# A change to a kernel

A Trainium2 kernel in Tile. Each change is traced through the code before it is run; then its result is given, and at the end why.

## The inputs

From the reference program:

~~~python
D_MODEL = 1024
BATCH = 1
SEQ = 1024
DEPTH = 1
GRID_W = 64
CTX_LEN = 256
N_DIR = 2
DN_HEADS = 4
DN_HEAD_DIM = 128
DN_WIDTH = DN_HEADS * DN_HEAD_DIM
DN_CHUNK = 64
SHORT_CONV = 3
S5_WIDTH = 512
S5_GROUP = 16
S5_GROUPS = S5_WIDTH // S5_GROUP
S5_STATE = 64
D_FF = 2816
FFN_CONV = 3
N_BRANCH = 2
N_MOD = 6
RMS_EPS = 1e-6
L2_EPS = 1e-6
IN_SIZES = (DN_WIDTH, DN_WIDTH, DN_WIDTH, DN_WIDTH, N_DIR * DN_HEADS, N_DIR * DN_HEADS, S5_WIDTH, D_MODEL, D_MODEL)
IN_COLS = 4 * DN_WIDTH + 2 * N_DIR * DN_HEADS + S5_WIDTH + N_BRANCH * D_MODEL
kernel_name = "hybrid_gdn_s5_convffn_block"
~~~

The reference program's inputs, by name, type and shape:

~~~text
x: float32 [1, 1024, 1024]
c: float32 [1, 1024]
ctx: float32 [1, 256, 1024]
c_ctx: float32 [1024]
w_ada: float32 [1, 1024, 6144]
b_ada: float32 [1, 6144]
norm1_w: float32 [1, 1024]
w_in: float32 [1, 1024, 4624]
dn_conv_w: float32 [1, 3, 1536]
dn_a_log: float32 [1, 2, 4]
dn_dt_bias: float32 [1, 2, 4]
dn_norm_w: float32 [1, 128]
w_a_out: float32 [1, 512, 1024]
s5_a_re: float32 [1, 2, 32, 64]
s5_a_im: float32 [1, 2, 32, 64]
s5_log_step: float32 [1, 2, 32]
s5_b_re: float32 [1, 2, 32, 64, 16]
s5_b_im: float32 [1, 2, 32, 64, 16]
s5_c_re: float32 [1, 2, 32, 16, 64]
s5_c_im: float32 [1, 2, 32, 16, 64]
s5_d: float32 [1, 512]
w_glu: float32 [1, 512, 1024]
b_glu: float32 [1, 1024]
w_b_out: float32 [1, 512, 1024]
w_o: float32 [1, 1024, 1024]
norm2_w: float32 [1, 1024]
w_up: float32 [1, 1024, 5632]
ffn_conv_w: float32 [1, 3, 3, 5632]
w_down: float32 [1, 2816, 1024]
norm_f_w: float32 [1024]
~~~

## The kernel

This version passes the check below. Parts that the changes do not touch are left out, as marked.

~~~python
from contextlib import ExitStack
import concourse.bass as bass
import concourse.tile as tile
from concourse import mybir
F32 = mybir.dt.float32
F32R = mybir.dt.float32r
F16 = mybir.dt.float16
BF16 = mybir.dt.bfloat16
AF = mybir.ActivationFunctionType
OP = mybir.AluOpType
PSUM = bass.MemoryType.PSUM
DRAM = bass.MemoryType.DRAM
D = 1024
T = 1024
TC = 256
TA = T + TC
KT = D // 128
# ... lines 18 to 27 left out
class Banks:
    def __init__(self, pool, bufs):
        self.pool, self.bufs = pool, bufs
    def tile(self, shape, dt, tag, name):
        return self.pool.tile(shape, dt, tag=tag, name=name, bufs=self.bufs[tag])
class Kernel:
    def __init__(self, tc, ins, out, stack):
        self.tc, self.nc, self.ins, self.out, self.es = tc, tc.nc, ins, out, stack
        self.dbg = {}
        self.flip = 0
    def pool(self, name, bufs=1, **kw):
        return self.es.enter_context(self.tc.tile_pool(name=name, bufs=bufs, **kw))
# ... lines 40 to 42 left out
    def copy(self, out, in_):
        self.flip ^= 1
        if self.flip:
            self.nc.scalar.copy(out, in_)
        else:
            self.nc.vector.tensor_copy(out, in_)
# ... lines 49 to 51 left out
    def rsqrt(self, pool, out, in_, mul, add, name):
        n = in_.shape[1]
        t = pool.tile([128, n], F32, name=name)
        self.nc.gpsimd.tensor_scalar(out=t, in0=in_, scalar1=mul, scalar2=add, op0=OP.mult, op1=OP.add)
        self.nc.gpsimd.tensor_tensor(out=out, in0=t, in1=self.mhalf[:, :n], op=OP.pow)
    def consts(self):
# ... lines 58 to 65 left out
        self.ones = c.tile([128, 128], F32, name="ones")
        nc.vector.memset(self.ones, 1.0)
# ... lines 68 to 71 left out
        at = 0
# ... lines 73 to 75 left out
        tp = ps.tile([128, 512], F32, tag="tp", name="rc_ps")
# ... lines 77 to 80 left out
    def startup(self, p, s5):
        nc, ins, ps = self.nc, self.ins, self.ps
        b_ada = ins["b_ada"].rearrange("o (r p) -> (o r) p", p=128)
        colA = self.rows_to_cols(p, ps, [
# ... lines 85 to 87 left out
            b_ada[0:16, :]], "colA")
        th = p.tile([128, 16], F32, name="th")
        nc.scalar.activation(th, colA[:, 0:16], AF.Tanh, scale=0.5)
        nc.vector.tensor_scalar(out=th, in0=th, scalar1=0.5, scalar2=0.5, op0=OP.mult, op1=OP.add)
        self.sT = self.cpool.tile([128, KT, 2], F32, name="sT")
        for r in range(2):
            nc.vector.tensor_mul(self.sT[:, :, r], th[:, r * 8:r * 8 + 8], colA[:, r * 8:r * 8 + 8])
        mods = [ps.tile([128, 512], F32, tag=("big" if i < 2 else "dl"), name="mods") for i in range(4)]
        xnT = p.tile([128, KT, TA], F32, name="xnT")
# ... lines 97 to 99 left out
        with self.tc.tile_pool(name="p0t", bufs=1, reuse_waits="tile") as tmp:
            todo = [(h, k) for h in range(2) for k in range(KT)]
            for i in range(NCH):
                src = ins["x"][0, i * 128:(i + 1) * 128, :] if i < 8 else ins["ctx"][0, (i - 8) * 128:(i - 7) * 128, :]
                xt = tmp.tile([128, D], F32, name="xt", bufs=3)
                nc.sync.dma_start(xt, src)
                sq = tmp.tile([128, D], BF16, name="sq")
                nc.scalar.activation(sq, xt, AF.Square, accum_out=ss[:, i:i + 1])
                self.rsqrt(p, rs[:, i:i + 1], ss[:, i:i + 1], 1.0 / D, EPS, "rst")
                nc.vector.tensor_scalar_mul(xt, xt, rs[:, i:i + 1])
                for g in range(2):
                    tp = ps.tile([128, 4, 128], F32, tag="tp", name="xtp")
                    for k in range(4):
                        self.transpose(tp[:, k, :], xt[:, (g * 4 + k) * 128:(g * 4 + k + 1) * 128])
                    self.copy(xnT[:, g * 4:g * 4 + 4, i * 128:(i + 1) * 128], tp)
                if i == 3:
                    next(s5)
                for h, k in todo[(8 * i) // 5:(8 * i + 8) // 5]:
                    wa = tmp.tile([128, D], F32, name="wa", bufs=4)
                    nc.sync.dma_start(wa, ins["w_ada"][0, k * 128:(k + 1) * 128, h * D:(h + 1) * D])
                    for b in range(2):
                        nc.tensor.matmul(mods[2 * h + b][:2, :], lhsT=self.sT[:, k, :], rhs=wa[:, b * 512:(b + 1) * 512],
                                         start=(k == 0), stop=(k == KT - 1))
        mcp = ps.tile([128, 16, 2], F32, tag="tp", name="mcp")
        for b in range(4):
            mrow = p.tile([2, 512], F32, name="mrow")
            self.copy(mrow, mods[b][:2, :])
            for i in range(4):
                self.transpose(mcp[:, 4 * b + i, :], mrow[:, i * 128:(i + 1) * 128])
        modc = p.tile([128, 16, 2], F32, name="modc")
        nc.vector.tensor_add(modc, mcp, colA[:, 24:40, None].to_broadcast([128, 16, 2]))
        am = p.tile([128, 8, 2], F32, name="am")
        nc.vector.scalar_tensor_tensor(out=am, in0=modc[:, 8:16, :], scalar=1.0,
                                       in1=colA[:, 16:24, None].to_broadcast([128, 8, 2]),
                                       op0=OP.add, op1=OP.mult)
        return xnT, am, modc
    def modulate(self, p, xnT, am, modc):
        nc = self.nc
        hp = self.es_hl.enter_context(self.tc.tile_pool(name="hl", bufs=1, side="right", reuse_waits="tile"))
        self.hl = [hp.tile([128, KT, T], F32R, name="hl_hi"), hp.tile([128, KT, T], F32R, name="hl_lo")]
        hp = self.es_hc.enter_context(self.tc.tile_pool(name="hc", bufs=1, side="right", reuse_waits="tile"))
        self.hc = [hp.tile([128, KT, TC], F32R, name="hc_hi"), hp.tile([128, KT, TC], F32R, name="hc_lo")]
        for r, (h, a, b) in enumerate(((self.hl, 0, T), (self.hc, T, TA))):
            for k in range(KT):
                x = xnT[:, k, a:b]
                am_, md = am[:, k, r:r + 1], modc[:, k, r:r + 1]
                nc.scalar.activation(h[0][:, k, :], x, AF.Identity, scale=am_, bias=md)
                nc.vector.tensor_scalar(out=x, in0=x, scalar1=am_, scalar2=md, op0=OP.mult, op1=OP.add)
# ... lines 148 to 152 left out
    def late_cols(self, p):
        ins = self.ins
        b_ada = ins["b_ada"].rearrange("o (r p) -> (o r) p", p=128)
        self.colB = self.rows_to_cols(p, self.ps, [
            ins["dn_conv_w"].rearrange("o t (r p) -> (o t r) p", p=128),
            ins["dn_norm_w"],
            ins["norm2_w"].rearrange("o (r p) -> (o r) p", p=128),
            b_ada[16:40, :],
            ins["b_glu"].rearrange("o (r p) -> (o r) p", p=128)], "colB")
        self.dnw = self.colB[:, 36:37]
    def w_tile(self, src, kt, split_scale=None):
        nc = self.nc
        m = src.shape[1]
        raw = self.wp.tile([128, KT, 128], F32, name="w_raw", bufs=2)
        nc.sync.dma_start(raw[:, :kt, :m], src.rearrange("(k p) m -> p k m", p=128))
        hi = self.wp.tile([128, KT, 128], F32R, name="w_hi", bufs=2)
        lo = self.wp.tile([128, KT, 128], F32R, name="w_lo", bufs=2)
        nc.scalar.copy(hi[:, :kt, :m], raw[:, :kt, :m])
        nc.gpsimd.tensor_sub(lo[:, :kt, :m], raw[:, :kt, :m], r32(hi[:, :kt, :m]))
        return hi, lo
    def gemm3(self, out, w, h, kt, m=128, sl=slice(None)):
        nc = self.nc
        n = 0
        for k in range(kt):
            for a, b in ((0, 0), (0, 1), (1, 0)):
                nc.tensor.matmul(out, lhsT=w[a][:, k, :m], rhs=h[b][:, k, sl], start=(n == 0), stop=(n == 3 * kt - 1))
                n += 1
    def proj(self, col, m=128, ctx=True):
        w = self.w_tile(self.ins["w_in"][0, :, col:col + m], KT)
        units = [(self.hl, slice(0, 512), 512), (self.hl, slice(512, 1024), 512)]
        if ctx:
            units.append((self.hc, slice(0, 256), 256))
        for i, (h, sl, n) in enumerate(units):
            ps = self.ps.tile([128, 512], F32, tag="big", name="pj")
            self.gemm3(ps[:m, :n], w, h, KT, m, sl)
            yield i, ps[:m, :n]
    def cmul(self, e, outr, outi, ar, ai, br, bi, t):
        e1, e2 = e
        e1.tensor_mul(t[0], ar, br)
        e2.tensor_mul(t[1], ai, bi)
        e1.tensor_mul(t[2], ar, bi)
        e2.tensor_mul(t[3], ai, br)
        e1.tensor_sub(outr, t[0], t[1])
        e2.tensor_add(outi, t[2], t[3])
    def s5_setup(self, sp, tmp):
        nc, ins, ps = self.nc, self.ins, self.ps
# ... lines 199 to 206 left out
        ap = ps.tile([128, 512], F32, tag="dl", name="a_ps")
# ... lines 208 to 213 left out
        def exp(x):
# ... lines 215 to 217 left out
            v.tensor_scalar(out=k, in0=x, scalar1=1.4426950408889634, scalar2=12582912.0, op0=OP.mult, op1=OP.add)
            v.tensor_scalar_add(k, k, -12582912.0)
            v.scalar_tensor_tensor(out=r, in0=k, scalar=-0.693359375, in1=x, op0=OP.mult, op1=OP.add)
            v.scalar_tensor_tensor(out=r, in0=k, scalar=2.12194440e-4, in1=r, op0=OP.mult, op1=OP.add)
            horner(q, r, [1 / 40320.0, 1 / 5040.0, 1 / 720.0, 1 / 120.0, 1 / 24.0, 1 / 6.0, 0.5, 1.0])
            v.tensor_scalar(out=b, in0=k, scalar1=8388608.0, scalar2=1065353216.0, op0=OP.mult, op1=OP.add)
            v.scalar_tensor_tensor(out=x, in0=q, scalar=1.0, in1=b.bitcast(F32), op0=OP.add, op1=OP.mult)
        def horner(out, x, coef):
            v.tensor_scalar_mul(out, x, coef[0])
            for k in coef[1:]:
                v.scalar_tensor_tensor(out=out, in0=out, scalar=k, in1=x, op0=OP.add, op1=OP.mult)
# ... lines 229 to 233 left out
        def reduce(x):
            k = t("red")
            v.tensor_scalar(out=k, in0=x, scalar1=0.15915494309189535, scalar2=12582912.0, op0=OP.mult, op1=OP.add)
            v.tensor_scalar_add(k, k, -12582912.0)
            for c in TWO_PI_PARTS:
                v.scalar_tensor_tensor(out=x, in0=k, scalar=-c, in1=x, op0=OP.mult, op1=OP.add)
# ... lines 240 to 246 left out
        v.scalar_tensor_tensor(out=s, in0=s, scalar=1.0, in1=ph, op0=OP.add, op1=OP.mult)
        horner(c, y, [1 / 87178291200.0, -1 / 479001600.0, 1 / 3628800.0, -1 / 40320.0, 1 / 720.0, -1 / 24.0, 0.5])
        v.tensor_scalar(out=c, in0=c, scalar1=-1.0, scalar2=1.0, op0=OP.mult, op1=OP.add)
# ... lines 250 to 258 left out
        v.scalar_tensor_tensor(out=em, in0=em, scalar=1.0, in1=pl, op0=OP.add, op1=OP.mult)
# ... lines 260 to 288 left out
        for _ in range(3):
            v.scalar_tensor_tensor(out=em, in0=em, scalar=2.0, in1=em, op0=OP.add, op1=OP.mult)
# ... lines 291 to 319 left out
        for i in range(2):
            bp = ps.tile([128, 16, G], F32, tag="dl", name="b_ps")
# ... lines 322 to 325 left out
        for i in range(2):
            cp = ps.tile([128, 4, 128], F32, tag="dl", name="c_ps")
# ... lines 328 to 348 left out
        for i, x in enumerate((ar, ai)):
            w = self.s5_w[:, i]
            nc.scalar.copy(w[0:64], x[0:64])
            nc.scalar.copy(w[64:128, :, 0:16], x[64:128, :, 15::-1])
            nc.scalar.copy(w[64:128, :, 16:28], x[64:128, :, 27:15:-1])
        self.s5_ph = sp.tile([128, 2, G, 8], F32, name="s5_ph")
        pg = tmp.tile([128, 2, G, 8], F32, name="pg")
        for i, x in enumerate((pr, pi)):
            nc.scalar.copy(self.s5_ph[0:64, i], x[0:64, :, 1:9])
            nc.scalar.copy(self.s5_ph[64:128, i], x[64:128, :, 8:0:-1])
            nc.scalar.copy(pg[0:64, i], x[0:64, :, 7::-1])
            nc.scalar.copy(pg[64:128, i], x[64:128, :, 0:8])
        self.s5_pg = sp.tile([128, 2, G, 8], F32, name="s5_pg")
        self.cmul(vv, self.s5_pg[:, 0], self.s5_pg[:, 1], pg[:, 0], pg[:, 1], bc(wr[:, 0], 8), bc(wi[:, 0], 8), ts(G, 8))
    def s5_half(self, p, hb, uc, ux, ysb):
        nc, ps = self.nc, self.ps
        v, g_ = nc.vector, nc.gpsimd
        g0 = hb * 4
        gs = slice(g0, g0 + 4)
# ... lines 368 to 395 left out
        for i in range(2):
            tp = ps.tile([128, 4, 128], F32, tag="tp", name="g_ps")
            for k in range(4):
                self.transpose(tp[:, k, :], gg[:, i, k].rearrange("p j q -> p (j q)"))
            self.copy(gt[:, i], tp)
        u = p.tile([128, 4, 192], F32, name="s5u")
        for k in range(2):
            tp = ps.tile([128, 512], F32, tag="tp", name="u_ps")
# ... lines 404 to 408 left out
            nc.scalar.copy(u[:, 2 * k:2 * k + 2, 0:160], tv)
            nc.scalar.copy(u[:, 2 * k:2 * k + 2, 160:192], tv[:, :, 0:32])
# ... lines 411 to 414 left out
        ef = ps.tile([128, 512], F32, tag="dl", name="ef_ps")
        eb = ps.tile([128, 512], F32, tag="dl", name="eb_ps")
        for k in range(4):
            g = g0 + k
            for i in range(2):
                for rows, out, lo in ((slice(0, 64), ef, 0), (slice(64, 128), eb, 1)):
# ... lines 421 to 427 left out
        nc.scalar.copy(e_sb[:, :, 0:112], eb[0:16, :448].rearrange("p (g c) -> p g c", g=4))
        nc.scalar.copy(e_sb[:, :, 128:240], ef[0:16, :448].rearrange("p (g c) -> p g c", g=4))
        nc.scalar.copy(e_sb[:, :, 112:128], ef[0:16, 448:512].rearrange("p (g c) -> p g c", g=4))
# ... lines 431 to 436 left out
        for k in range(2):
            ks = slice(2 * k, 2 * k + 2)
            sp_ = []
            for i in range(2):
                s = ps.tile([128, 512], F32, tag="dl", name="s_ps")
# ... lines 442 to 456 left out
        for i in range(2):
            v.tensor_tensor_scan(out=zo[0:64, i, 2:770], data0=rf[0:64], data1=z[i][0:64], initial=0.0,
                                 op0=OP.mult, op1=OP.add)
            v.tensor_tensor_scan(out=zo[64:128, i, 767::-1], data0=rf[64:128, ::-1], data1=z[i][64:128, ::-1],
                                 initial=0.0, op0=OP.mult, op1=OP.add)
# ... lines 462 to 471 left out
        yp = ps.tile([128, 4, 128], F32, tag="dl", name="y_ps")
# ... lines 473 to 478 left out
        self.copy(ysb[:, :, (hb % 2) * 4:(hb % 2) * 4 + 4, :].rearrange("c i g q -> c g i q"),
                  yp.rearrange("c g (i q) -> c g i q", i=8))
    def u_proj(self, p, u_d):
        for ct in range(4):
            for i, pj in self.proj(C_U + ct * 128):
                n = pj.shape[1]
                t = p.tile([128, 512], F32, tag="gth", name="ust", bufs=2)
                self.copy(t[:, :n], pj)
                self.nc.sync.dma_start(u_d[ct][:, i * 512:i * 512 + n], t[:, :n])
    def s5(self, p, u_d, y_d):
        nc, ps = self.nc, self.ps
        for ct in range(4):
# ... lines 491 to 494 left out
            for k in range(2):
                for src, dst, n in ((ut[:, 0:T], uc, 128), (ut[:, T:TA], ux, 32)):
                    tp = ps.tile([128, 4, 128], F32, tag="tp", name="u1_ps")
                    for j in range(4):
                        self.transpose(tp[:n, j, :], src[:, 4 * k + j::8])
                    self.copy(dst[:, :, 4 * k:4 * k + 4, :].rearrange("c g j q -> c j g q"),
# ... lines 501 to 505 left out
            for k in range(2):
                tp = ps.tile([128, 4, 128], F32, tag="tp", name="y1_ps")
# ... lines 508 to 510 left out
                self.copy(yt[:, :, 4 * k:4 * k + 4].rearrange("p c i -> p i c"), tp)
            nc.sync.dma_start(y_d[ct], yt.rearrange("p c i -> p (c i)"))
    def gates(self, p, z_d, g7_d, g8_d):
        nc = self.nc
        for col, n, dst in ((C_G8, 8, g8_d), (C_G7, 8, g7_d), (C_Z, 4, z_d)):
            for ct in range(n):
                for i, pj in self.proj(col + ct * 128, ctx=False):
                    th = p.tile([128, 512], F32, tag="gth", name="gth", bufs=2)
                    nc.scalar.activation(th, pj, AF.Tanh, scale=0.5)
                    if dst is z_d:
                        nc.vector.scalar_tensor_tensor(out=th, in0=th, scalar=1.0, in1=pj, op0=OP.add, op1=OP.mult)
                    nc.sync.dma_start(dst[ct][:, i * 512:(i + 1) * 512], th)
    def decay_setup(self, tmp):
        nc, ins, ps = self.nc, self.ins, self.ps
# ... lines 525 to 527 left out
        for i, pj in self.proj(C_BA, 16):
            self.copy(bat[:, i * 512:i * 512 + pj.shape[1]], pj)
        bp = ps.tile([128, NCH, 16], F32, tag="tp", name="ba_ps")
# ... lines 531 to 552 left out
        for k in (15.0, 13.0, 11.0, 9.0, 7.0, 5.0, 3.0):
            v.scalar_tensor_tensor(out=e, in0=e, scalar=2.0 / k, in1=y, op0=OP.add, op1=OP.mult)
        v.scalar_tensor_tensor(out=e, in0=e, scalar=2.0, in1=s, op0=OP.add, op1=OP.mult)
        v.scalar_tensor_tensor(out=x, in0=x, scalar=0.0, in1=e, op0=OP.max, op1=OP.add)
# ... lines 557 to 565 left out
        dp = ps.tile([128, 3, NCH, 8], F32, tag="tp", name="dec_ps")
        for r in range(2):
            hs = slice(4 * r, 4 * r + 4)
            for k, m in enumerate(((self.m_le, self.m_gt, self.ones), (self.m_ge, self.m_lt, self.ones))[r]):
# ... lines 570 to 574 left out
    def qkv(self, cv, which):
        nc, ps = self.nc, self.ps
        v = nc.vector
        cw = self.colB
# ... lines 579 to 592 left out
        def project(n, what, h):
# ... lines 594 to 596 left out
            for i, pj in self.proj(col, ctx=what != "q"):
                at = TC + 3 + i * 512 if i < 2 else 1
                nc.scalar.copy(raw[:, at:at + pj.shape[1]], pj)
# ... lines 600 to 603 left out
            v.scalar_tensor_tensor(out=cc, in0=raw[:, o0:W - 2], scalar=cw[:, ci:ci + 1], in1=cc,
                                   op0=OP.mult, op1=OP.add)
            v.scalar_tensor_tensor(out=cc, in0=raw[:, o0 + 2:W], scalar=cw[:, 24 + ci:25 + ci], in1=cc,
                                   op0=OP.mult, op1=OP.add)
            for a, b in segs(what):
                nc.scalar.activation(raw[:, a + 1:b + 1], c[:, a:b], AF.Tanh, scale=0.5)
                v.scalar_tensor_tensor(out=c[:, a:b], in0=raw[:, a + 1:b + 1], scalar=1.0, in1=c[:, a:b],
                                       op0=OP.add, op1=OP.mult)
# ... lines 612 to 614 left out
        def tokens(what, h, c):
            out = []
            for c0, c1 in groups(what):
                m = c1 - c0
                tp = ps.tile([128, 4, 128], F32, tag="tp", name="kq_ps")
                for k in range(m):
                    t0 = (c0 + k) * 128 + (0 if c0 == 0 else 2)
                    self.transpose(tp[:, k, :], c[:, t0:t0 + 128])
                if what == "v":
                    nc.scalar.activation(self.vtok[:, c0:c1, h, :], tp[:, :m], AF.Copy, scale=0.5)
# ... lines 625 to 632 left out
                dst = self.ktok[:, c0:c1, h, :] if what == "k" else cv.tile([128, 4, 128], F32, name="qtok", bufs=2)
                v.tensor_mul(dst, tp[:, :m], rs[:, :m, None].to_broadcast([128, m, 128]))
                out.append(dst)
            return out
        def back(what, h, dsts):
            for (c0, c1), dst in zip(groups(what), dsts):
                dT = self.kT[:, h, c0:c1, :] if what == "k" else self.qT[:, h, c0 - NCX:c1 - NCX, :]
                tq = ps.tile([128, 4, 128], F32, tag="tp", name="kqT_ps")
                for k in range(c1 - c0):
                    self.transpose(tq[:, k, :], dst[:, k, :])
                self.copy(dT, tq[:, :c1 - c0])
# ... lines 644 to 652 left out
        nc, ins = self.nc, self.ins
# ... lines 654 to 664 left out
    def delta_pre(self, p, n, cs):
        nc, ps = self.nc, self.ps
        v, g_ = nc.vector, nc.gpsimd
        X = 2 * NH
# ... lines 669 to 680 left out
        for r in range(2):
            c = cs[r]
            hs = slice(4 * r, 4 * r + 4)
            sp = bank("p1")
# ... lines 685 to 696 left out
            kp = grp(bank("p1"))
# ... lines 698 to 706 left out
        nc.scalar.copy(uh, u)
        g_.tensor_sub(ul, u, uh)
        G = [slice(32 * g, 32 * g + 32) for g in range(4)]
# ... lines 710 to 722 left out
        for l in range(1, 5):
# ... lines 724 to 728 left out
            for g in G:
                nc.scalar.copy(pe[g, :, g], pp[g])
            rp = bank()[:, :256].rearrange("p (x i) -> p x i", x=X)
            for x in range(X):
                nc.tensor.matmul(rp[:, x, :], lhsT=pe[:, x, :], rhs=R[:, x, :], start=True, stop=True)
            Rn, Q = cm("Rc"), cm("Qc")
            v.tensor_add(Rn, rp, R)
# ... lines 736 to 760 left out
        for r in range(2):
            hs = slice(4 * r, 4 * r + 4)
            for a, b in pairs(r):
                nc.scalar.copy(Qf[G[b], hs, G[a]], q5[G[b]])
                v.tensor_copy(Rf[G[a], hs, G[b]], r5[G[a]])
        H = (slice(0, 64), slice(64, 128))
# ... lines 767 to 783 left out
        for r in range(2):
            A, B = H[r], H[1 - r]
            hs = slice(4 * r, 4 * r + 4)
            nc.scalar.copy(Qf[B, hs, A], q6[B])
# ... lines 788 to 792 left out
        dl = p.tile([128, X, 128], F16, name="dl")
        for r in range(2):
            hs = slice(4 * r, 4 * r + 4)
# ... lines 796 to 803 left out
            nc.scalar.copy(eh[:, hs], e[:, hs])
# ... lines 805 to 811 left out
            nc.scalar.copy(dl[:, hs], d)
            for h in range(NH):
                x = 4 * r + h
                nc.tensor.matmul(d[:, h, :], lhsT=eh[:, x, :], rhs=dl[:, x, :], start=False, stop=(h == NH - 1),
# ... lines 816 to 820 left out
    def delta_step(self, p, c, r, pre, first, last):
        nc, ps = self.nc, self.ps
        v = nc.vector
        R2, at = pre
        lat = c >= NCX
        hs = slice(4 * r, 4 * r + 4)
# ... lines 827 to 832 left out
        else:
# ... lines 834 to 836 left out
            for h in range(NH):
                v.scalar_tensor_tensor(out=y[:, h], in0=kp[:, h], scalar=self.egn[:, c, 4 * r + h:4 * r + h + 1],
                                       in1=self.vtok[:, c, h], op0=OP.mult, op1=OP.add)
            src = y
        tp = ps.tile([128, NH, 128], F32, tag="st", name="ty_ps")
# ... lines 842 to 845 left out
        if not last:
            dp = ps.tile([128, NH, 128], F32, tag="st", name="ds_ps")
            for h in range(NH):
                nc.tensor.matmul(dp[:, h, :], lhsT=kd[:, h, :], rhs=vn[:, h, :], start=True, stop=True)
            Sn = p.tile([128, NH, 128], F32, name="S%d" % r, bufs=2)
            if S is None:
                v.tensor_copy(Sn, dp)
            else:
                for h in range(NH):
                    v.scalar_tensor_tensor(out=Sn[:, h], in0=S[:, h], scalar=self.dec[:, 2, c, 4 * r + h:4 * r + h + 1],
                                           in1=dp[:, h], op0=OP.mult, op1=OP.add)
            self.S[r] = Sn
        if lat:
            o = self.o[:, c - NCX]
            qp = ps.tile([128, NH, 128], F32, tag="st", name="qk_ps")
            for h in range(NH):
                nc.tensor.matmul(qp[:, h, :], lhsT=self.kT[:, h, c, :], rhs=self.qT[:, h, c - NCX, :],
                                 start=True, stop=True)
            v.tensor_mul(at, qp, at)
            op = ps.tile([128, NH, 128], F32, tag="st", name="oa_ps")
            for h in range(NH):
                nc.tensor.matmul(op[:, h, :], lhsT=at[:, h, :], rhs=vn[:, h, :], start=True, stop=True)
            oq = ps.tile([128, NH, 128], F32, tag="st", name="oq_ps")
            for h in range(NH):
                nc.tensor.matmul(oq[:, h, :], lhsT=self.qT[:, h, c - NCX, :], rhs=S[:, h, :], start=True, stop=True)
            if first:
                nc.scalar.copy(o, op)
            else:
                v.tensor_add(o, op, o)
            for h in range(NH):
                v.scalar_tensor_tensor(out=o[:, h], in0=oq[:, h], scalar=self.dec[:, 0, c, 4 * r + h:4 * r + h + 1],
                                       in1=o[:, h], op0=OP.mult, op1=OP.add)
    def delta_post(self, p, c, z_d):
        nc, ps = self.nc, self.ps
        o = self.o[:, c]
        ss = p.tile([128, NH], F32, name="oss")
        sq = p.tile([128, 128], F32, name="osq")
        for h in range(NH):
            nc.scalar.activation(sq, o[:, h], AF.Square, accum_out=ss[:, h:h + 1])
        rs = p.tile([128, NH], F32, name="ors")
        self.rsqrt(p, rs, ss, 4.0 / 128, 4.0 * EPS, "ort")
        on = p.tile([128, NH, 128], F32, name="on")
        nc.gpsimd.tensor_tensor(on, o, rs[:, :, None].to_broadcast([128, NH, 128]), op=OP.mult)
        tp = ps.tile([128, NH, 128], F32, tag="st", name="on_ps")
        for h in range(NH):
            self.transpose(tp[:, h, :], on[:, h, :])
        sz = p.tile([128, NH, 128], F32, name="sz", bufs=1)
        nc.sync.dma_start(sz, z_d[:, :, c * 128:(c + 1) * 128].rearrange("h p t -> p h t"))
        f = "p h t -> p (h t)"
        nc.vector.scalar_tensor_tensor(out=o.rearrange(f), in0=tp.rearrange(f), scalar=self.dnw, in1=sz.rearrange(f),
                                       op0=OP.mult, op1=OP.mult)
    def delta(self, p, z_d):
        self.S = [None, None]
        order = (list(range(NCH)), list(range(NCX))[::-1] + list(range(NCX, NCH))[::-1])
        seen = set()
        for n in range(NCH):
            pre = self.delta_pre(p, n, (order[0][n], order[1][n]))
            for r in range(2):
                c = order[r][n]
                self.delta_step(p, c, r, pre[r], (c not in seen), n == NCH - 1)
                if c in seen and c >= NCX:
                    self.delta_post(p, c - NCX, z_d)
# ... lines 908 to 940 stand in the diff
        nc.vector.scalar_tensor_tensor(out=self.a2, in0=self.modc[:, 16:24], scalar=1.0, in1=self.colB[:, 37:45],
                                       op0=OP.add, op1=OP.mult)
        self.bglu = dst.tile([128, 8], F32, name="bglu")
        nc.vector.tensor_scalar_mul(self.bglu, self.colB[:, 69:77], 0.5)
    def split(self, pair, sl, x, eng=None):
        self.nc.scalar.copy(pair[0][sl], x)
        (eng or self.nc.gpsimd).tensor_sub(pair[1][sl], x, r32(pair[0][sl]))
    def glu(self, gp, tmp, y_d):
        nc, ps, ins = self.nc, self.ps, self.ins
        y = [tmp.tile([128, 4, T], F32R, name="y_hi"), tmp.tile([128, 4, T], F32R, name="y_lo")]
        for ct in range(4):
            yt = tmp.tile([128, T], F32, name="yld", bufs=2)
            nc.sync.dma_start(yt, y_d[ct])
            nc.scalar.activation(yt, yt, AF.Gelu_apprx_tanh)
            self.split(y, (slice(None), ct), yt, nc.vector)
        self.gl = [gp.tile([128, 4, T], F32R, name="gl_hi"), gp.tile([128, 4, T], F32R, name="gl_lo")]
        for ct in range(4):
            w1 = self.w_tile(ins["w_glu"][0, :, ct * 128:(ct + 1) * 128], 4)
            w2 = self.w_tile(ins["w_glu"][0, :, 512 + ct * 128:512 + (ct + 1) * 128], 4)
            pp = []
            for w in (w1, w2):
                pp.append(ps.tile([128, T], F32, tag="up", name="gl12", bufs=3))
                for i in range(2):
                    sl = slice(i * 512, (i + 1) * 512)
                    self.gemm3(pp[-1][:, sl], w, y, 4, sl=sl)
            z1 = tmp.tile([128, T], F32, name="z1")
            t2 = tmp.tile([128, T], F32, name="t2")
            for i in range(2):
                sl = slice(i * 512, (i + 1) * 512)
                nc.scalar.activation(z1[:, sl], pp[0][:, sl], AF.Identity, scale=0.5, bias=self.bglu[:, ct:ct + 1])
                nc.scalar.activation(t2[:, sl], pp[1][:, sl], AF.Tanh, scale=0.5, bias=self.bglu[:, 4 + ct:5 + ct])
                nc.vector.scalar_tensor_tensor(out=t2[:, sl], in0=t2[:, sl], scalar=1.0, in1=z1[:, sl],
                                               op0=OP.add, op1=OP.mult)
                self.split(self.gl, (slice(None), ct, sl), t2[:, sl], nc.vector)
    def merge(self, mp, tmp, g7_d, g8_d):
        nc, ps, ins = self.nc, self.ps, self.ins
        self.mix = [[mp[i].tile([128, KT, 512], F32R, name="mix%d_%s" % (i, e)) for e in ("hi", "lo")] for i in range(2)]
        ya = [tmp.tile([128, NH, T], F32R, name="ya_hi"), tmp.tile([128, NH, T], F32R, name="ya_lo")]
        for c in range(NCH - NCX):
            self.split(ya, (slice(None), slice(None), slice(c * 128, (c + 1) * 128)), self.o[:, c], nc.vector)
        for ct in range(KT):
            cs = slice(ct * 128, (ct + 1) * 128)
            wb = self.w_tile(ins["w_b_out"][0, :, cs], 4)
            wa = self.w_tile(ins["w_a_out"][0, :, cs], 4)
            tb = tmp.tile([128, T], F32, name="t8", bufs=2)
            nc.sync.dma_start(tb, g8_d[ct])
            ta = tmp.tile([128, T], F32, name="t7", bufs=2)
            nc.sync.dma_start(ta, g7_d[ct])
            for w, h, t in ((wb, self.gl, tb), (wa, ya, ta)):
                pp = ps.tile([128, T], F32, tag="up", name="pab", bufs=3)
                for i in range(2):
                    sl = slice(i * 512, (i + 1) * 512)
                    self.gemm3(pp[:, sl], w, h, 4, sl=sl)
                nc.vector.scalar_tensor_tensor(out=t, in0=t, scalar=1.0, in1=pp, op0=OP.add, op1=OP.mult)
            nc.gpsimd.tensor_add(ta, ta, tb)
            for i in range(2):
                self.split(self.mix[i], (slice(None), ct), ta[:, i * 512:(i + 1) * 512])
    def out_proj(self, tmp, i, side):
        nc, ps, ins = self.nc, self.ps, self.ins
        def add(ct, ot):
            tp = ps.tile([128, 4, 128], F32, tag="dn", name="ot_ps", bufs=2)
# ... lines 1002 to 1005 left out
        for ct in range(KT):
            for _ in range(2):
                next(side, None)
            cs = slice(ct * 128, (ct + 1) * 128)
            w = self.w_tile(ins["w_o"][0, :, cs], KT)
            pw = ps.tile([128, 512], F32, tag="up", name="pw", bufs=3)
            self.gemm3(pw, w, self.mix[i], KT)
            ot = tmp.tile([128, 512], F32, name="ot", bufs=2)
            nc.scalar.activation(ot, pw, AF.Copy, scale=self.mod2h[:, ct:ct + 1])
            if ct:
                add(ct - 1, last)
            last = ot
        add(KT - 1, last)
    def norm2(self, hp, tmp, g):
        nc, ps = self.nc, self.ps
        h2 = [hp.tile([128, KT, 512], F32R, name="h2%d_%s" % (g, e)) for e in ("hi", "lo")]
        self.h2.append(h2)
        xs = []
        for i in range(4):
            x2 = self.x2[:, 4 * g + i]
            ss = tmp.tile([128, 1], F32, name="n2ss", bufs=2)
            xn = tmp.tile([128, D], F32, name="xn", bufs=4)
            nc.scalar.activation(xn, x2, AF.Square, accum_out=ss)
            rs = tmp.tile([128, 1], F32, name="n2rs", bufs=2)
            self.rsqrt(tmp, rs, ss, 1.0 / D, EPS, "n2t")
# ... lines 1031 to 1033 left out
        for k in range(KT):
# ... lines 1035 to 1038 left out
            nc.vector.tensor_scalar(out=h, in0=tp, scalar1=self.a2[:, k:k + 1], scalar2=self.modc[:, 8 + k:9 + k],
                                    op0=OP.mult, op1=OP.add)
            self.split(h2, (slice(None), k), h, nc.vector)
            yield
    def up_weights(self, ct):
        return self.w_tile(self.ins["w_up"][0, :, ct * 128:(ct + 1) * 128], KT)
    def up_start(self, w):
        u = self.ps.tile([128, T], F32, tag="up", name="up_ps", bufs=3)
        self.gemm3(u[:, 0:512], w, self.h2[0], KT)
        return u
    def ffn(self, fp, begun):
        nc, ins, ps = self.nc, self.ins, self.ps
# ... lines 1051 to 1055 left out
        def conv(ct, halves=1):
# ... lines 1057 to 1059 left out
            self.gemm3(u[:, 512:1024], w, self.h2[1], KT)
            if order:
                begun.append((self.up_weights(order.pop(0)), None))
            acc = fp.tile([128, T], F32, tag="cacc", name="cacc", bufs=3)
            ui = u.rearrange("p (r c) -> p r c", c=64)
            ai = acc.rearrange("p (r c) -> p r c", c=64)
            nr = 16 // halves
            for f in range(halves):
                sl = slice(f * nr * 64, (f + 1) * nr * 64)
                nc.scalar.activation(acc[:, sl], u[:, sl], AF.Copy, scale=cw[:, 4 * NFT + ct:4 * NFT + ct + 1])
                for dy in (-1, 0, 1):
                    for dx in (-1, 0, 1):
# ... lines 1072 to 1075 left out
                        c0, c1 = max(0, -dx), 64 - max(0, dx)
                        o = ai[:, r0:r1, c0:c1]
                        v.scalar_tensor_tensor(out=o, in0=ui[:, r0 + dy:r1 + dy, c0 + dx:c1 + dx],
                                               scalar=cw[:, t * NFT + ct:t * NFT + ct + 1], in1=o,
                                               op0=OP.mult, op1=OP.add)
                yield acc, sl
# ... lines 1082 to 1093 left out
                    x2 = self.x2[:, i, h * 512:(h + 1) * 512]
                    v.tensor_add(x2, dn, x2)
        def down_last(old, new, is_):
            banks = []
            for i in is_:
                if i % 4 < 3:
                    u = ps.tile([128, T], F32, tag="up", name="dn2_ps", bufs=3)
                    banks.append([u[:, 0:512], u[:, 512:1024]])
                else:
                    banks.append([ps.tile([128, 512], F32, tag="dn", name="dn_ps", bufs=2) for _ in range(2)])
                for h in range(2):
                    products(banks[-1][h], old, i, h, True, False)
            for i, bk in zip(is_, banks):
                for h in range(2):
                    products(bk[h], new, i, h, False, True)
                for h in range(2):
                    x2 = self.x2[:, i, h * 512:(h + 1) * 512]
                    v.tensor_add(x2, bk[h], x2)
                self.final(fp, i)
        def down_weights(j):
            raw = fp.tile([128, D], F32, tag="wd_raw", name="wd_raw", bufs=2)
            nc.sync.dma_start(raw, ins["w_down"][0, j * 128:(j + 1) * 128, :])
            nc.gpsimd.tensor_mul(raw, raw, self.mod5)
            wd = [fp.tile([128, D], F32R, name="wd_hi", bufs=3), fp.tile([128, D], F32R, name="wd_lo", bufs=3)]
            self.split(wd, slice(None), raw)
            return wd
        gs, wds = [], []
        for j in range(nj):
            end = j == nj - 1
            for ga, sl in conv(j):
                nc.scalar.activation(ga, ga, AF.Silu)
            if j:
                wds.append(down_weights(j - 1))
            if end:
                wds.append(down_weights(j))
                self.nf = fp.tile([128, D], F32, tag="wd_raw", name="nf", bufs=2)
                nc.sync.dma_start(self.nf, ins["norm_f_w"][None, :].to_broadcast([128, D]))
            gp = [fp.tile([128, T], F32R, name="g_hi", bufs=3), fp.tile([128, T], F32R, name="g_lo", bufs=3)]
            for va, sl in conv(nj + j, 1 + end):
                (v if end else nc.gpsimd).tensor_mul(va[:, sl], va[:, sl], ga[:, sl])
                self.split(gp, (slice(None), sl), va[:, sl])
            gs.append(gp)
            if not end and len(wds) >= GD:
                down(list(zip(gs, wds))[:GD])
                gs, wds = gs[GD:], wds[GD:]
        pend = list(zip(gs, wds))
        down_last(pend[:-1], pend[-1:], range(4))
        down_last(pend[:-1], pend[-1:], range(4, 8))
    def final(self, tmp, i):
        nc = self.nc
        x2 = self.x2[:, i]
        sq = tmp.tile([128, D], F32, tag="cacc", name="fsq", bufs=3)
        ss = tmp.tile([128, 1], F32, name="fss", bufs=2)
        nc.scalar.activation(sq, x2, AF.Square, accum_out=ss)
        rs = tmp.tile([128, 1], F32, name="frs", bufs=2)
        self.rsqrt(tmp, rs, ss, 1.0 / D, EPS, "frt")
        nc.vector.scalar_tensor_tensor(out=sq, in0=x2, scalar=rs, in1=self.nf, op0=OP.mult, op1=OP.mult)
        nc.sync.dma_start(self.out[0, i * 128:(i + 1) * 128, :], sq)
    def ffn_cols(self, tmp, dst):
        nc, ps = self.nc, self.ps
        rows = self.ins["ffn_conv_w"].rearrange("o a b (r p) -> (o a b r) p", p=128)
        n = 9 * NFT
# ... lines 1156 to 1162 stand in the diff
            nc.vector.tensor_copy(self.colC[:, a:a + m], tp[:, :m])
    def run(self):
        tc = self.tc
        def P(**kw):
            return tc.tile_pool(bufs=1, reuse_waits="tile", **kw)
        self.consts()
        dp = self.pool("scratch", space=DRAM)
        y_d = dp.tile([4, 128, T], F32, name="y_d")
        z_d = dp.tile([4, 128, T], F32, name="z_d")
        u_d = dp.tile([4, 128, TA], F32, name="u_d")
        g7_d = dp.tile([8, 128, T], F32, name="g7_d")
        g8_d = dp.tile([8, 128, T], F32, name="g8_d")
# ... lines 1175 to 1181 stand in the diff
                with P(name="s5p") as sp:
                    with P(name="p0") as p0:
                        with P(name="s5tmp", side="right") as tmp:
                            s5 = self.s5_setup(sp, tmp)
# ... lines 1186 to 1198 stand in the diff
            kvs = self.es.enter_context(ExitStack())
# ... lines 1200 to 1205 stand in the diff
                self.qkv(cv, ("q",))
        with ExitStack() as rs:
            op = rs.enter_context(P(name="op", side="right"))
            self.o = op.tile([128, NCH - NCX, NH, 128], F32, name="o")
            with P(name="ps2", space=PSUM) as pp, P(name="dp") as d:
# ... lines 1211 to 1217 stand in the diff
            with ExitStack() as m0, ExitStack() as m1:
                mp = [None, m1.enter_context(P(name="mix1"))]
                mp[0] = m0.enter_context(P(name="mix0"))
                with P(name="gl") as gp:
                    with P(name="glt") as tmp:
                        self.glu(gp, tmp, y_d)
                    with P(name="mgt") as tmp:
                        self.merge(mp, tmp, g7_d, g8_d)
                rs.close()
                xp = self.es.enter_context(P(name="x2", side="right"))
                self.x2 = xp.tile([128, 8, D], F32, name="x2")
                for i in range(8):
                    self.nc.sync.dma_start(self.x2[:, i], self.ins["x"][0, i * 128:(i + 1) * 128, :])
                self.h2 = []
                hp = self.es.enter_context(P(name="h2_0", side="right"))
                with P(name="opt") as tmp:
                    self.out_proj(tmp, 0, iter(()))
                m0.close()
                with P(name="opt") as tmp:
                    n2 = self.norm2(hp, tmp, 0)
                    self.out_proj(tmp, 1, n2)
                    hp = self.es.enter_context(P(name="h2_1", side="right"))
                    begun = []
                    for ct in (0, NFT // 2):
                        w = self.up_weights(ct)
                        begun.append((w, self.up_start(w)))
                    for _ in self.norm2(hp, tmp, 1):
                        pass
        with P(name="ffn") as fp:
            self.ffn(fp, begun)
def const_arrays():
    import numpy as np
    k = np.arange(128)[:, None]
    i = np.arange(128)[None, :]
    cm = np.stack([k == i, k <= i, k > i, k >= i, k < i], axis=1).astype(np.float32)
    lv = []
    for s in (1, 2, 4, 8, 16, 32, 64):
        blk = ((k ^ i) // s) == 1
        lv.append(-(blk & (k < i)).astype(np.float16))
    up = np.stack(lv, axis=1)
    rs = np.ones((128, 192), np.float32)
    rs[:64, 0] = 0.0
    rs[64:, 191] = 0.0
    return {"s5_reset": rs, "consts": cm, "lvl_f": up, "lvl_b": np.ascontiguousarray(up.transpose(2, 1, 0))}
_INS = ["x", "c", "ctx", "c_ctx", "w_ada", "b_ada", "norm1_w", "w_in", "dn_conv_w", "dn_a_log", "dn_dt_bias",
        "dn_norm_w", "w_a_out", "s5_a_re", "s5_a_im", "s5_log_step", "s5_b_re", "s5_b_im", "s5_c_re",
        "s5_c_im", "s5_d", "w_glu", "b_glu", "w_b_out", "w_o", "norm2_w", "w_up", "ffn_conv_w", "w_down",
        "norm_f_w"]
def build(tc, ins, out):
    with ExitStack() as es:
        Kernel(tc, ins, out, es).run()
def kernel(**inputs):
    import numpy as np
    import concourse.bacc as bacc
    from concourse.bass_utils import run_bass_kernel_spmd
    nc = bacc.Bacc("TRN2", target_bir_lowering=False, num_devices=1)
    arrays, ins = {}, {}
    given = {n: np.ascontiguousarray(inputs[n]) for n in _INS}
    given.update(const_arrays())
    for n, a in given.items():
        arrays["in_" + n] = a
        ins[n] = nc.dram_tensor("in_" + n, a.shape, mybir.dt.from_np(a.dtype), kind="ExternalInput").ap()
    out = nc.dram_tensor("out_0", (1, T, D), F32, kind="ExternalOutput").ap()
# ... lines 1281 to 1284 left out
~~~

## The check

Each version is built for the chip and then run in the instruction-level simulator with its race detector on. The run must end, and the outputs must be finite and agree with the reference within bounds. A version can fail by a data race, a semaphore race, a deadlock, NaN or inf, wrong values, a read of memory that it has not written, or a refusal by the build. The simulator fills memory that was never written with NaN and refuses most reads of bytes that still belong to an earlier tile. Tile gives a tile its slot at its first write; tiles of one tag take their slots in the order in which the code first writes them, while other ready work may be reordered; a deadlock over slots is found when the kernel is built. The race detector takes semaphore waits and drains, with what follows from them, as order. Queue order serves between TensorE's matmuls and transposes, except in the row-tile case below; on another engine it does not order a compute instruction's write after an earlier compute instruction's read, whatever the distance. It also counts as data races, when nothing orders them, two engines on one PSUM bank and 32-partition quadrant, reads included; two matmuls from different row tiles of one tiling mode into one bank and quadrant; and two Pool instructions in which different Q7 cores both read or both write the same 16 partitions, the cores being counted from each operand's start partition. A wait on an engine's compute instruction covers its earlier compute instructions. Most reads of SBUF or PSUM bytes last written under another tensor's name are refused, padding included.

## Change 1, to the kernel above

~~~diff
--- before.py
+++ after.py
@@ -908,33 +908,34 @@
                 seen.add(c)
     def ada_late(self, p, dst):
         nc, ps, ins = self.nc, self.ps, self.ins
-        mp = ps.tile([128, 512], F32, tag="tp", name="ada_ps")
+        self.modc = dst.tile([128, 24], F32, name="modc")
+        self.mod5 = dst.tile([128, D], F32, name="mod5")
         for m in range(4):
-            acc = p.tile([128, D], F32, name="ada_acc")
-            for k in range(KT):
-                wa = p.tile([128, D], F32, name="ada_w", bufs=2)
-                nc.sync.dma_start(wa, ins["w_ada"][0, k * 128:(k + 1) * 128, (2 + m) * D:(3 + m) * D])
-                if k == 0:
-                    nc.vector.tensor_scalar_mul(acc, wa, self.sT[:, k, 0:1])
+            for i in range(2):
+                sl = slice(i * 512, (i + 1) * 512)
+                acc = p.tile([128, 512], F32, name="ada_acc")
+                for k in range(KT):
+                    wa = p.tile([128, 512], F32, name="ada_w", bufs=3)
+                    c0 = (2 + m) * D + i * 512
+                    nc.sync.dma_start(wa, ins["w_ada"][0, k * 128:(k + 1) * 128, c0:c0 + 512])
+                    if k == 0:
+                        nc.vector.tensor_scalar_mul(acc, wa, self.sT[:, k, 0:1])
+                    else:
+                        nc.vector.scalar_tensor_tensor(out=acc, in0=wa, scalar=self.sT[:, k, 0:1], in1=acc,
+                                                       op0=OP.mult, op1=OP.add)
+                mp = ps.tile([128, 512], F32, tag="dl", name="ada_ps")
+                if m < 3:
+                    for j in range(4):
+                        nc.tensor.matmul(mp[:, j:j + 1], lhsT=acc[:, j * 128:(j + 1) * 128], rhs=self.ones[:, 0:1],
+                                         start=True, stop=True)
+                    c0 = m * 8 + i * 4
+                    nc.vector.tensor_add(self.modc[:, c0:c0 + 4], mp[:, 0:4], self.colB[:, 45 + c0:49 + c0])
                 else:
-                    nc.vector.scalar_tensor_tensor(out=acc, in0=wa, scalar=self.sT[:, k, 0:1], in1=acc,
-                                                   op0=OP.mult, op1=OP.add)
-            if m < 3:
-                for i in range(8):
-                    nc.tensor.matmul(mp[:, m * 8 + i:m * 8 + i + 1], lhsT=acc[:, i * 128:(i + 1) * 128],
-                                     rhs=self.ones[:, 0:1], start=True, stop=True)
-            else:
-                br = p.tile([1, D], F32, name="ada_b")
-                nc.sync.dma_start(br, ins["b_ada"][:, 5 * D:6 * D])
-                self.mod5 = dst.tile([128, D], F32, name="mod5")
-                for i in range(2):
-                    rp = ps.tile([128, 512], F32, tag="dl", name="mod5_ps")
-                    sl = slice(i * 512, (i + 1) * 512)
-                    nc.tensor.matmul(rp, lhsT=self.ones, rhs=acc[:, sl], start=True, stop=False)
-                    nc.tensor.matmul(rp, lhsT=self.ones[0:1, :], rhs=br[:, sl], start=False, stop=True)
-                    self.copy(self.mod5[:, sl], rp)
-        self.modc = dst.tile([128, 24], F32, name="modc")
-        nc.vector.tensor_add(self.modc, mp[:, 0:24], self.colB[:, 45:69])
+                    br = p.tile([1, 512], F32, tag="ada_b", name="ada_b")
+                    nc.sync.dma_start(br, ins["b_ada"][:, 5 * D + i * 512:5 * D + (i + 1) * 512])
+                    nc.tensor.matmul(mp, lhsT=self.ones, rhs=acc, start=True, stop=False)
+                    nc.tensor.matmul(mp, lhsT=self.ones[0:1, :], rhs=br, start=False, stop=True)
+                    self.copy(self.mod5[:, sl], mp)
         self.mod2h = dst.tile([128, 8], F32, name="mod2h")
         nc.vector.tensor_scalar_mul(self.mod2h, self.modc[:, 0:8], 0.5)
         self.a2 = dst.tile([128, 8], F32, name="a2")
@@ -1156,7 +1157,7 @@
         self.colC = dst.tile([128, n], F32, name="colC")
         for a in range(0, n, 128):
             m = min(128, n - a)
-            rt = tmp.tile([128, 128], F32, name="crow", bufs=2)
+            rt = tmp.tile([128, 128], F32, tag="ada_b", name="crow")
             nc.sync.dma_start(rt[:m], rows[a:a + m, :])
             tp = ps.tile([128, 512], F32, tag="tp", name="crow_ps")
             self.transpose(tp[:, :m], rt[:m, :])
@@ -1175,7 +1176,7 @@
         late = self.pool("late")
         with ExitStack() as p1:
             self.wp = p1.enter_context(P(name="w1", side="right"))
-            self.ps = Banks(p1.enter_context(P(name="ps", space=PSUM)), {"big": 3, "tp": 2, "dl": 3})
+            self.ps = Banks(p1.enter_context(P(name="ps", space=PSUM)), {"big": 2, "tp": 3, "dl": 3})
             self.es_hl = p1.enter_context(ExitStack())
             self.es_hc = p1.enter_context(ExitStack())
             with P(name="gth") as gth:
@@ -1186,13 +1187,10 @@
                             mods = self.startup(p0, s5)
                             next(s5, None)
                         self.modulate(p0, *mods)
+                    self.late_cols(gth)
                     self.u_proj(gth, u_d)
                     with P(name="s5") as s5:
                         self.s5(s5, u_d, y_d)
-                with P(name="ada") as tmp:
-                    self.late_cols(tmp)
-                    self.ada_late(tmp, late)
-                    self.ffn_cols(tmp, late)
                 self.gates(gth, z_d, g7_d, g8_d)
                 with P(name="ba") as tmp:
                     self.decay_setup(tmp)
@@ -1200,6 +1198,9 @@
             self.kv = kvs.enter_context(P(name="kv"))
             with P(name="cv") as cv:
                 self.qkv(cv, ("k", "v"))
+                with P(name="ada") as tmp:
+                    self.ada_late(tmp, late)
+                    self.ffn_cols(tmp, late)
             self.es_hc.close()
             self.kvq = kvs.enter_context(P(name="kvq"))
             with P(name="cvq") as cv:
@@ -1211,7 +1212,6 @@
                 self.ps = Banks(pp, {"pa": 2, "pb": 2, "p1": 1, "st": 3})
                 self.delta_setup(d)
                 self.delta(d, z_d)
-                tc.print_pool_usage_by_space(bass.MemoryType.SB)
             kvs.close()
             self.wp = self.es.enter_context(P(name="w2"))
             self.ps = self.es.enter_context(P(name="ps3", space=PSUM))
~~~

### Trace

1. Hunks in order.
- `ada_late`: the single `mp` (tag "tp") becomes eight tiles of tag "dl", one per (m, i). `acc` shrinks to [128,512]. `wa` becomes [128,512] with bufs=3. `br` becomes [1,512] with tag "ada_b". `modc` is written in six 4-column pieces and `mod5` in two halves.
- `ffn_cols`: `rt` [128,128] joins tag "ada_b", with one slot instead of two.
- PSUM slots: "big" goes from 3 to 2, "tp" from 2 to 3, "dl" stays 3.
- `late_cols` moves ahead of `u_proj` and allocates from `gth`. `ada_late` and `ffn_cols` leave that place.
- `ada_late` and `ffn_cols` now run in pool "ada" inside pool "cv", after `qkv(cv, ("k","v"))`.
- A print is removed.

2. Lifetime of `colB`. `self.colB = self.rows_to_cols(p, self.ps, [...], "colB")` now has `p = gth`. Pool `gth` closes after `decay_setup`, before `self.kv` and `cv` open. Later readers are `qkv` (`cw = self.colB`), `ada_late` (`colB[:, 45+c0:49+c0]`, `colB[:, 37:45]`, `colB[:, 69:77]`) and `delta_post` (`self.dnw = self.colB[:, 36:37]`). Does the tile die with `gth`? The allocating lines of `rows_to_cols` are left out. The printed passing code constrains them: it called `late_cols(tmp)` with pool "ada", which closed before `gates`, and `qkv` and `delta_post` still read `colB` after pools "ba", "kv", "cv" and "dp" had opened and been written. Either the result tile lives outside `p`, or its bytes survived those pools. The first reading fits the later name check on reads; under it `gth` only gains the staging rows. The `ada_late` reads that now fall after the close come earlier than the `delta_post` read that already worked.

3. Order of first write and first read. `late_cols` runs after `modulate`, before every reader. `sT` is in `self.cpool` and is written in `startup`. `self.ones` comes from `consts`. Printed readers of `ada_late` outputs are `bglu` in `glu`, `mod2h` in `out_proj`, `a2` and `modc[:, 8+k]` in `norm2`, and `mod5` in `down_weights`. `colC` is used in `ffn`. All come after `delta`, so after the new position. `gates` reads none of them. The printed lines of `decay_setup` and `qkv` read none either. The `modc` in `modulate` is the local returned by `startup`, not `self.modc`.

4. "big" with two slots: can it deadlock? `mods = [ps.tile(..., tag=("big" if i < 2 else "dl"))...]` holds two "big" and two "dl". `todo[(8*i)//5:(8*i+8)//5]` covers 0:1 at i=0, 8:9 at i=5 and 14:16 at i=9, so all 16 entries. `mods[0]` and `mods[1]` fill both "big" slots and are released by `self.copy(mrow, mods[b][:2, :])`. No printed line of `s5_setup` takes "big"; it uses "dl" and "tp". Two live tiles fit two slots exactly. In `proj`, each `pj` is consumed by the caller before the next is created: `self.copy(t[:, :n], pj)` in `u_proj`, the activation and the `scalar_tensor_tensor` in `gates`, the copies in `decay_setup` and `project`. Unit 2 waits for the reader of unit 0, which depends only on unit 0's matmuls and an SBUF tile. No cycle forms. The bank total is 2+3+3 = 8 banks of 2 KiB, equal to the eight the Trainium skill's page "PSUM — Partial Sum Buffer" gives.

5. Indices in `ada_late`. `c0 = (2+m)*D + i*512` gives 2048 at (0,0), 3584 at (1,1) and 5632 at (3,1), ending at 6144 = 6·D, which is in bounds. After the k loop `c0` is reassigned to `m*8 + i*4`: 0, 4, 8, 12, 16, 20. The next (m, i) recomputes it inside the k loop before its DMA. The old column `m*8 + i_old` held features `i_old*128` onward; the new column `m*8 + i*4 + j` holds features `i*512 + j*128`, so `i_old = 4i + j`, the same mapping. The bias slices run from 45:49 to 65:69 and cover the old 45:69. All 24 columns of `modc` are written before `mod2h` and `a2` read them.

6. PSUM accumulation. For m<3, four matmuls with `start=True, stop=True` write `mp[:, j:j+1]`. By the same page, a first matmul clears the written-bits of the bank, not its data, and nothing accumulates afterwards, so columns 0 to 3 keep their values. `tensor_add` reads only `mp[:, 0:4]`, with one PSUM input and one SBUF input, which VectorE allows. For m=3, `matmul(mp, lhsT=self.ones, rhs=acc, start=True)` writes all 128 partitions × 512 columns and sets their bits. The K=1 matmul with `br` then adds. Is that pair a row-tile race? Both operands start at partition 0, so the row position is 0 for both, and queue order on TensorE serves. `br` covers `5*D + i*512` up to 6144 at most. The `mod5` halves are both written.

7. Slot cycles in "ada". `acc` has one slot: its next tile is first written after the matmuls that read the previous one, and those need only a "dl" slot. `wa` has three slots, each freed by the vector instruction for its k. "dl" has three slots, each freed by the add or copy directly after its matmuls. The printed lines of `qkv` use "big" and "tp". Tag "ada_b" runs br0, br1, rt0, rt1 and so on through one slot: br0 is freed by its matmul, br1 likewise, and rt0 by `self.transpose(tp[:, :m], rt[:m, :])`. Every tile's reader precedes the next tile's write in code order, so the chain ends.

8. Stale bytes in the shared slot. `br` is written whole by its DMA and read whole. `rt[:m]` is written by DMA and only `rt[:m, :]` is read, 512 bytes per partition inside a 2048-byte slot. The leftover `br` bytes at offsets 512 to 2048 of partition 0 are never read under the name `crow`. `tp[:, :m]` is written and copied over the same range.

9. SBUF space. Pool "ada" holds `acc` 2048 + `wa` 3×2048 + "ada_b" 2048 = 10240 bytes per partition, plus the column tiles of `late`. It is now live with `hl` (2×32768), `hc` (2×8192), `w1` (6×4096), `late` (`mod5` 4096 plus small tiles), `kv` and `cv`. The printed part sums to about 121 KiB against roughly 208 KiB usable. The allocations of `kv` and `cv` (`kT`, `ktok`, `vtok`, `raw`, `c`) are left out, so the total cannot be formed. `gth` grows by the staging of `late_cols` while `p0`, `s5p` and `s5` are live; that growth is small, and those totals are also left out.

10. Neighbours. The moved instructions share VectorE, TensorE and the sync queue with the tail of `qkv`, but "ada" opens inside "cv" on separate bytes. Reuse of closed pools' bytes is covered by `reuse_waits="tile"`. The `self.copy` alternation keeps its parity after the move: `ada_late` still makes two calls. No hand-written wait is removed.

11. Weighing. No printed line shows a fault. The open risks: a build refusal for SBUF space with "ada" on top of "kv" and "cv"; a slot deadlock if a left-out line holds a third "big" tile; the reads of `colB` after `gth` closes, if the tile lies in `gth`. The riskiest new access is the single-slot "ada_b" shared by `br` and `rt`, closed by `nc.sync.dma_start(rt[:m], ...)` covering exactly what the transpose reads. The forecast is a pass, with space as the main doubt.

Verdict before the run: it passes the check (chance of passing: 70 in 100).

### Result

The version passed the check.

## Why change 1 passed

A near version deadlocked:

~~~text
DeadlockException: Deadlock detected!
Tile mods_108 (needed by I-305, InstMatmult from kernel.py::121) is waiting for a slot of tag 'big' of pool 'ps' (bufs=1); all of that tag's slots are held by mods_107.
Tile wa_444 (needed by I-445, InstDMACopy from kernel.py::119) is waiting for a slot of tag 'wa' (without tag= or offset=, a tile's tag is its name) of pool 'p0t' (bufs=4); all of that tag's slots are held by wa_302, wa_326, wa_330, wa_354.
Tile w_raw_2731 (needed by I-2732, InstDMACopy from kernel.py::167) is waiting for a slot of tag 'w_raw' (without tag= or offset=, a tile's tag is its name) of pool 'w1' (bufs=2); all of that tag's slots are held by w_raw_1019, w_raw_1109.
[cut]
~~~

From that version to this one (the hunks that bear on the fault; 5 others are left out):

~~~diff
--- before.py
+++ after.py
@@ -1176,5 +1177,5 @@
         with ExitStack() as p1:
             self.wp = p1.enter_context(P(name="w1", side="right"))
-            self.ps = Banks(p1.enter_context(P(name="ps", space=PSUM)), {"big": 1, "tp": 3, "dl": 4})
+            self.ps = Banks(p1.enter_context(P(name="ps", space=PSUM)), {"big": 2, "tp": 3, "dl": 3})
             self.es_hl = p1.enter_context(ExitStack())
             self.es_hc = p1.enter_context(ExitStack())
~~~

The tightest place is the cut of "big" from 3 slots to 2. In `startup`, `tag=("big" if i < 2 else "dl")` puts `mods[0]` and `mods[1]` on that tag. For h=0, the loop `for b in range(2)` feeds both from the same `wa` tile at each k of 0 to 7, so both must be live together. `"big": 2` is exactly that count.

The near version had `"big": 1`. Its message has `mods_108` waiting for the slot held by `mods_107`, and `wa_444` waiting while four `wa` tiles hold all of `bufs=4`. These are likely k=0 to 3, each unread by its b=1 matmul, with `wa_444` as k=4. `mods[0]` cannot finish without k=4 to 7, so `self.copy(mrow, mods[b][:2, :])` never frees the slot. The `w_raw` wait is likely downstream.

The rule comes from the code and the message: a tag needs as many slots as it has tiles that must be live together. The same `startup` lines stand in the passing versions, protected by 3 slots and now by 2. Printed later users of "big" consume each `pj` in turn. The total is 2+3+3 = 8 banks, the number in the Trainium skill's page "PSUM — Partial Sum Buffer". That deadlock yields no program. The passing version on a chip: not run.

The trace in hindsight. Step 4 decided it: "Two live tiles fit two slots exactly". It did not name the shared `wa` tile with `bufs=4`, which closes the cycle at one slot. One statement there is not borne out by the printed lines, though left-out lines may hold a "tp" tile: of `s5_setup`, "it uses "dl" and "tp""; its printed PSUM tiles `a_ps`, `b_ps` and `c_ps` are all "dl".

Step 9's "about 121 KiB" is miscounted: its printed terms give 10240 + 65536 + 16384 + 24576 + 4096 = 120832 bytes, which is 118 KiB before the small tiles. Step 11 named "ada_b" the riskiest new access and space the main doubt; the near run points at the "big" count.

Steps 2, 9 and 10 rested on left-out lines: the allocation of `colB`, the `kv` and `cv` sizes, and any `self.copy` inside `rows_to_cols`. Step 4 assumed NCH = 10. The pass settles SBUF space, the third-"big"-tile deadlock and the `colB` read, for the build and simulator.

To carry over. When a change lowers a PSUM tag's slot count, count the tiles of that tag that accumulate in the same loop from a shared input tile, as `mods[0]` and `mods[1]` do from `wa`. The slot count must reach that number when the input has fewer buffers than the loop has trips.
